# A change to a kernel

A Trainium2 kernel in raw Bass. Each change is traced through the code before it is run; then its result is given, and at the end why.

## The inputs

From the reference program:

~~~python
D_MODEL = 1024
BATCH = 1
SEQ = 1024
DEPTH = 1
DEC_BATCH = 1
DEC_SEQ = 64
PAST_LEN = 512
CHUNK = 64
Q_BLOCK = 128
N_MEM = 256
EPS = 1e-6
BRANCH_W = D_MODEL // 2
N_BRANCH = 3
SB_HEADS = 8
SB_DIM = BRANCH_W // SB_HEADS
SB_W = SB_HEADS * SB_DIM
GLA_HEADS = 4
GLA_DK = 64
GLA_DV = BRANCH_W // GLA_HEADS
GLA_K = GLA_HEADS * GLA_DK
GLA_V = GLA_HEADS * GLA_DV
GLA_RANK = 16
GLA_TAU = 16.0
MEM_HEADS = 4
MEM_DIM = BRANCH_W // MEM_HEADS
MEM_W = MEM_HEADS * MEM_DIM
SPLITS = (SB_W, SB_W, SB_W, GLA_K, GLA_K, GLA_V, GLA_RANK, GLA_V, MEM_W, N_BRANCH * D_MODEL)
IN_W = SB_W * 3 + GLA_K * 2 + GLA_V * 2 + GLA_RANK + MEM_W + N_BRANCH * D_MODEL
N_GROUPS = 4
EXPERTS_PER_GROUP = 8
N_EXPERTS = N_GROUPS * EXPERTS_PER_GROUP
TOP_K = 2
D_EXPERT = D_MODEL // 2
MOE_BLOCK = 128
kernel_name = 'hybrid_stream_sb_gla_hmoe_step'
~~~

The reference program's inputs, by name, type and shape:

~~~text
x_prompt: float32 [1, 1024, 1024]
x_sample: float32 [1, 64, 1024]
mem_prompt: float32 [1, 256, 1024]
cache_sb_k: float32 [1, 1, 512, 8, 64]
cache_sb_v: float32 [1, 1, 512, 8, 64]
state_gla: float32 [1, 1, 4, 64, 128]
cache_mem_k: float32 [1, 1, 256, 4, 128]
cache_mem_v: float32 [1, 1, 256, 4, 128]
norm_mix: float32 [1, 1024]
w_in: float32 [1, 1024, 6672]
w_gla_a2: float32 [1, 16, 256]
b_gla_a: float32 [1, 256]
gla_norm: float32 [1, 512]
norm_mem: float32 [1, 1024]
w_mem_kv: float32 [1, 1024, 1024]
w_branch: float32 [1, 3, 512, 1024]
w_out: float32 [1, 1024, 1024]
norm_ffn: float32 [1, 1024]
w_coarse: float32 [1, 1024, 4]
b_coarse: float32 [1, 4]
w_fine: float32 [1, 4, 1024, 8]
b_fine: float32 [1, 4, 8]
w_e_gate: float32 [1, 32, 1024, 512]
w_e_up: float32 [1, 32, 1024, 512]
w_e_down: float32 [1, 32, 512, 1024]
norm_final: float32 [1024]
~~~

## The kernel

This version passes the check below. Parts that the changes do not touch are left out, as marked.

~~~python
from contextlib import ExitStack
import concourse.bass as bass
from concourse import mybir
F32 = mybir.dt.float32
F32R = mybir.dt.float32r
BF16 = mybir.dt.bfloat16
I32 = mybir.dt.int32
U32 = mybir.dt.uint32
ACT = mybir.ActivationFunctionType
ALU = mybir.AluOpType
AX = mybir.AxisListType
P = 128
D = 1024
KC = D // P
SEQ, DEC = 1024, 64
T = SEQ + DEC
NT = 9
FULL = SEQ // P
GROUPS = [(0, 384), (384, 384), (768, 320)]
WIDE = [(0, 512), (512, 512), (1024, 64)]
PAST, NMEM, CH = 512, 256, 64
# ... lines 22 to 28 left out
NG, EPG, NE = 4, 8, 32
DE = 512
MAIN = 128
OVER = (2 * T) // (MAIN + 1)
SLOTS = (NE + OVER) * P
def rows_of(t):
    return P if t < FULL else DEC
class Stage(ExitStack):
# ... lines 37 to 40 left out
    def semaphore(self, name):
# ... lines 42 to 50 left out
        last = nc.tensor.matmul(out, wh, xh, start=False, stop=(i == len(parts) - 1))
    return last
def build(nc, io, stop_after=99):
    top = ExitStack()
    xp = io["x_prompt"].rearrange("b t d -> (b t) d")
    xs = io["x_sample"].rearrange("b t d -> (b t) d")
# ... lines 57 to 63 stand in the diff
        uid[0] += 1
        return nc.alloc_sbuf_tensor_at(f"{name}_{uid[0]}", shape, dt, offset=BASE + off)
    BASE = 16512
    TW = T * 4
    XH, XL = 0, KC * TW
    OS = 2 * KC * TW
    OG, OM = OS + 4 * TW, OS + 8 * TW
    RING = OS + 12 * TW
    CON = RING + 9 * 4096
# ... lines 73 to 87 left out
    def sems(ctx, prefix, names):
        return [ctx.semaphore(f"{prefix}_{n}") for n in names.split()]
# ... lines 90 to 162 left out
    with ExitStack() as own, Stage(nc) as ctx:
# ... lines 164 to 166 left out
        half = lambda t, i: t[:, 512 * i:512 * i + 512]
# ... lines 168 to 183 left out
        scored, sdone, scanned, tfilled, tcopied, used, ocopied, overlaid = sems(
# ... lines 185 to 187 left out
        block = ctx.enter_context(nc.Block())
# ... lines 189 to 197 left out
        def _(sp):
# ... lines 199 to 202 left out
            def weights(dst, c0, sem):
                for c in range(4):
                    sp.dma_start(dst[:, 2 * c:2 * c + 2, :], w_in_k[:, 2 * c:2 * c + 2, c0:c0 + BW]).then_inc(sem[c], 16)
# ... lines 206 to 271 left out
        def _(pool):
# ... lines 273 to 275 left out
            nc.gpsimd.affine_select(out=ident[:, :], in_=ident[:, :], compare_op=ALU.not_equal, fill=1.0,
                                    base=0, pattern=[[-1, P]], channel_multiplier=1)
# ... lines 278 to 764 left out
    S = at("S", [P, 19, P], F32, o2 + 6144)
# ... lines 766 to 782 left out
    G, E = [la, bs], [tt, qr]
# ... lines 784 to 791 left out
    with ExitStack() as own, Stage(nc) as ctx:
        pj2, qk, ub, ob = [own.enter_context(nc.psum_tensor(n, [P, 1024], F32)) for n in ("gproj", "gpair", "gupd", "gout")]
        QB = [qk[:, 0:512], qk[:, 512:1024], ub[:, 0:512], ub[:, 512:1024], qk[:, 0:512]]
        TB, VB = ob[:, 0:512], [ob[:, 512:1024], qk[:, 512:1024], ub[:, 0:512]]
        half = lambda t, i: t[:, 512 * i:512 * i + 512]
# ... lines 797 to 808 left out
        g_in = [g_in0, g_in1, g_in2]
        block = ctx.enter_context(nc.Block())
# ... lines 811 to 874 left out
        def _(pool):
            nc.gpsimd.memset(keep[:, :], 1.0)
            nc.gpsimd.tensor_tensor(osq[:, 0, 0:P], above[:, :], ident[:, :], ALU.add)
            for a in atm:
                nc.gpsimd.memset(a[:, :, :], 0.0)
            nc.gpsimd.memset(S[:, 0, :], 0.0)
            nc.gpsimd.memset(gvn[:, FULL, :], 0.0)
            pool.drain()
            nc.gpsimd.memset(blk(keep[:, :])[:, :, 0:1], 0.0)
            nc.gpsimd.memset(osq[0:CH, 0, CH:P], 0.0)
            pool.drain()
            nc.gpsimd.tensor_copy(cmask[:, :], osq[:, 0, 0:P])
            pool.drain()
            pool.sem_inc(consts, 1)
# ... lines 889 to 1108 left out
            def drain(j):
                b, g = units[j]
                kind, i = BLOCKS[b]
                c0, n = (0, NMEM) if kind in ("mk", "mv") else GROUPS[g]
                act.wait_ge(projected, j + 1)
                scale = 1.0
                if kind == "q":
                    if i:
                        act.wait_ge(qd_ready, 1)
                    dst, scale = qr[:, c0:c0 + n], CH ** -0.5
                elif kind == "k":
                    if i:
                        act.wait_ge(turned, 3)
                    dst = ke[:, c0:c0 + n]
                elif kind == "v":
                    vi = 3 * i + g
                    if vi >= 4:
                        act.wait_ge(turned, [3, 12][(vi - 4) // 6] + (vi - 4) % 6 + 1)
                    dst = vT[vi % 4][:, 0:n]
                elif kind == "mq":
                    dst, scale = mqT[:, c0:c0 + n], P ** -0.5
                    act.wait_ge(mnormed, 2)
                elif kind in ("mk", "mv"):
                    dst = (mkT if kind == "mk" else mvT)[:, :]
                elif kind == "gate":
                    dst = sg[g][:, 0:n]
                else:
                    if i < 2:
                        act.wait_ge(qd_ready, 2)
                        act.wait_ge(ke_ready, 2)
                    else:
                        act.wait_ge(siled, i - 1)
                    dst = G[i % 2][:, c0:c0 + n]
                nc.scalar.activation(dst, half(pj2, j % 2)[:, 0:n], ACT.Copy, scale=scale).then_inc(drained, 1)
# ... lines 1143 to 1262 left out
        def _(ve):
# ... lines 1264 to 1317 left out
            def advance(p, t):
# ... lines 1319 to 1323 left out
                for u in range(rows_of(t) // CH):
                    c = 2 * t + u
                    src, dst = (c, c + 1) if c < 16 else (17, 18)
# ... lines 1327 to 1381 left out
            def memory_head(h):
# ... lines 1383 to 1388 left out
                def scale(a):
                    r, k = (P, 2) if a < 4 else (DEC, 1)
                    ve.wait_ge(expd, 5 * h + a + 1)
                    nc.vector.reciprocal(stat[0:r, 32 + 2 * a:32 + 2 * a + k], stat[0:r, 16 + 2 * a:16 + 2 * a + k])
                    ve.drain()
                    for i in range(k):
                        last = nc.vector.tensor_scalar(pt[a % 2][0:r, i, :], pt[a % 2][0:r, i, :],
                                                       stat[0:r, 32 + 2 * a + i:33 + 2 * a + i], None, ALU.mult)
                    last.then_inc(scaled, 1)
# ... lines 1398 to 1468 left out
    psum = [top.enter_context(nc.psum_tensor(f"bank{i}", [P, 512], F32)) for i in range(8)]
    PA, PB, TB, Z0, Z1, A0, A1, OB = psum
# ... lines 1471 to 1486 left out
    nil = at("nil", [P, 256], F32, o5 + 12800)
# ... lines 1488 to 1498 left out
    hrow = lambda n, rows: hlast[0:rows, :, :] if n == FULL else mixT[0:rows, :, n * P:n * P + P]
    wide = lambda ap: ap.rearrange("p (k c) -> p k c", c=P)
# ... lines 1501 to 1504 left out
    wts = at("wts", [P, NT, 2], F32, f)
    sidx = [at("sidx", [P, NT], I32, f + 96 + 64 * k) for k in range(2)]
# ... lines 1507 to 1512 left out
    oh = at("oh", [P, 2, NT, NE], F32, f)
    rk = at("rk", [P, NT, 2], F32, f + 2304)
    eid = at("eid", [P, NT, 2], F32, f + 2400)
    lgd = at("lgd", [P, NT, NG], F32, f + 2496)
    dif = at("dif", [P, NT], F32, f + 2656)
# ... lines 1518 to 1529 left out
    ioti = at("ioti", [P, P], I32, f + 1248)
    tok = at("tok", [P, NT], I32, f + 1760)
    tokf = at("tokf", [P, NT], F32, f + 1824)
# ... lines 1533 to 1539 stand in the diff
    novi = at("novi", [P, NE], I32, f + 2912)
    pre = at("pre", [P, NE], F32, f + 3040)
    pair = at("pair", [P, NT, 2], F32, f + 3168)
    isov = at("isov", [P, NT, 2], F32, f + 3264)
    tot = at("tot", [P, NT], F32, f + 3360)
    zero32 = at("zero32", [P, NE], F32, f + 3424)
# ... lines 1546 to 1552 stand in the diff
    halves = [(kind, n, h) for m in range(NE + 1) for kind, n in (("g", m), ("u", m), ("d", m - 1))
              for h in range(2) if 0 <= n < NE]
    place = {half: q for q, half in enumerate(halves)}
    RAW, HI = 8, 6
# ... lines 1557 to 1567 left out
    e0 = OS + 49152
    xe = [at("xe", [P, D], F32, e0 + 4096 * i) for i in range(2)]
    xeh = [at("xeh", [P, KC, P], F32R, e0 + 8192 + 4096 * i) for i in range(2)]
    xel = [at("xel", [P, KC, P], F32R, e0 + 16384 + 4096 * i) for i in range(2)]
    hth = [at("hth", [P, 4, P], F32R, e0 + 24576 + 2048 * i) for i in range(2)]
# ... lines 1573 to 1579 stand in the diff
    wux = at("wux", [P, KC, DE], F32, 16384)
    wdx = at("wdx", [P, 4, D], F32, 32768)
    xex = at("xex", [P, D], F32, e0)
# ... lines 1583 to 1585 left out
    yex = at("yex", [P, D], F32, e0 + 12288)
    fours = lambda t: t[:, :].rearrange("p (k n) -> p k n", k=4)
    twos = lambda t: t[:, :].rearrange("p (k n) -> p k n", k=2)
    with Stage(nc) as ctx:
        g_in0, g_in1, b_in0, b_in1, g_high, g_low, b_high, b_low, o_high, o_low, projected, gated, branched, weighed, \
            merged, cleared = sems(ctx, "mx", "g_in0 g_in1 b_in0 b_in1 g_high g_low b_high b_low o_high o_low projected "
# ... lines 1592 to 1609 stand in the diff
        hbanks = [[PA, PB], [Z0, Z1]]
        wbr = io["w_branch"][0, :, :, :].rearrange("n (c p) d -> n p c d", p=P)
        def further(eng, body):
            eng.wait_ge(found, 1)
            many = eng.value_load(ovi[0:1, OVER:OVER + 1], min_val=0, max_val=OVER)
            with eng.If(many > 0):
                if eng.engine == nc.gpsimd.engine:
                    for k in range(2):
                        for t in range(NT):
# ... lines 1619 to 1625 stand in the diff
                            e = None
                            if eng.engine == nc.sync.engine:
                                e = eng.value_load(ovi[0:1, bass.ds(i * 2 + u, 1)], min_val=0, max_val=NE - 1)
# ... lines 1629 to 1634 stand in the diff
                    sp.wait_ge(projected, 3 * i - 6)
                c0 = C_GT + n * D + d * P
                if i >= 2:
                    sp.dma_start(graw[i % 2][:, :, :], w_in_k[:, :, c0:c0 + P]).then_inc(g_in[i % 2], 16)
                if i == LEAD - 2:
                    sp.wait_ge(branched, 6 * KC)
                    for k in range(4):
                        sp.dma_start(wor[k][:, :], io["w_out"][0, P * k:P * k + P, :]).then_inc(wo_in[k], 16)
                if i >= 2:
                    sp.wait_ge(branched, 3 * min(i, LEAD + 1) - 3)
                if i > LEAD + 1:
                    break
                sp.dma_start(braw[i % 2][:, :, :], wbr[n, :, :, d * P:(d + 1) * P]).then_inc(b_in[i % 2], 16)
            sp.wait_ge(projected, 3 * STEPS - 3)
            for k in range(4, 8):
                sp.dma_start(wor[k][:, :], io["w_out"][0, P * k:P * k + P, :]).then_inc(wo_in[k], 16)
            sp.wait_ge(branched, 3 * STEPS - 6)
            sp.dma_start(braw[1][:, :, :], wbr[2, :, :, (KC - 1) * P:KC * P]).then_inc(b_in[1], 16)
            for t in range(2):
                sp.dma_start(xt[t][:, :], xp[t * P:t * P + P, :]).then_inc(x_in[t], 16)
            for q in range(3):
                sp.dma_start(half_view(raw[q], q), half_src(q)).then_inc(loaded[q], 16)
            sp.wait_ge(branched, 3 * STEPS)
            sp.dma_start(gb[:, :], io["norm_ffn"][0, :].partition_broadcast(P)).then_inc(gain_in, 16)
# ... lines 1659 to 1666 stand in the diff
            sp.wait_ge(used, len(halves))
            def body(b, e):
                sp.wait_ge(more_down, b + 1)
                sp.sem_inc(passed, 1)
                sp.dma_start(wgx[:, :, :], wgd[bass.ds(e, 1), :, :, :].rearrange("e p k n -> (e p) k n")).then_inc(more_g, 16)
                sp.dma_start(wux[:, :, :], wud[bass.ds(e, 1), :, :, :].rearrange("e p k n -> (e p) k n")).then_inc(more_u, 16)
                sp.dma_start(wdx[:, :, :], wdd[bass.ds(e, 1), :, :, :].rearrange("e p k n -> (e p) k n")).then_inc(more_d, 16)
            further(sp, body)
        @block.gpsimd
        def _(pool):
# ... lines 1677 to 1682 left out
            pool.dma_start(br[:, 0:NG], io["b_coarse"][0, :].partition_broadcast(P)).then_inc(router_in, 16)
            pool.dma_start(br[:, NG:NG + NE],
# ... lines 1685 to 1698 stand in the diff
            nc.gpsimd.memset(eid[:, :, :], 0.0)
            nc.gpsimd.memset(lgd[:, :, :], 0.0)
            nc.gpsimd.memset(dif[:, :], 0.0)
# ... lines 1702 to 1704 left out
            nc.gpsimd.tensor_copy(iot[:, :], ioti[:, :])
# ... lines 1706 to 1734 stand in the diff
            def gate(i):
# ... lines 1736 to 1738 left out
                for g, (c0, m) in enumerate(GROUPS):
# ... lines 1740 to 1754 left out
            def project(n, half, k0, k1):
                u, rows = n % 2, rows_of(n)
# ... lines 1757 to 1773 left out
            def turn(n, parts=(0, 1)):
                rows = rows_of(n)
# ... lines 1776 to 1785 left out
            def route(n, k0=0, k1=KC):
                rows = rows_of(n)
# ... lines 1788 to 1798 left out
                if k1 == KC:
                    last.then_inc(logged, 1)
            def count(n):
                rows = rows_of(n)
                pe.wait_ge(picked, n + 1)
                nc.tensor.matmul(OB[0:rows, 64:64 + NE], above[0:rows, 0:rows], oht[0:rows, :], start=True, stop=False)
                nc.tensor.matmul(OB[0:rows, 64:64 + NE], ones[:, 0:rows], ohs[:, :], start=False, stop=True).then_inc(ranked, 1)
            def keep(count):
                for _ in range(count):
                    nc.tensor.transpose(Z0[:, 0:P], ident[:, :], ident[:, :])
# ... lines 1809 to 1817 stand in the diff
            part(1)
# ... lines 1819 to 1851 left out
            enlist(FULL)
# ... lines 1853 to 1858 stand in the diff
                pe.wait_ge(fetched[n % 2], 16 * (n // 2) + 16)
                for q in range(2):
                    if n:
                        pe.wait_ge(xlow, 2 * n - 1 + q)
# ... lines 1863 to 1866 left out
                    last.then_inc(xturned, 1)
            def up(n, kind, bank):
                if n:
                    pe.wait_ge(silued if kind == "g" else multiplied, n)
                for h in range(2):
                    q = place[kind, n, h]
                    pe.wait_ge(xlow, 2 * n + 1 + h)
                    pe.wait_ge(lowed, q + 1)
# ... lines 1875 to 1880 left out
                    last.then_inc(used, 1)
            def turn_h(n):
# ... lines 1883 to 1888 stand in the diff
                last.then_inc(gturned, 1)
            def down(n, h0=0, h1=2):
                pe.wait_ge(hlow, n + 1)
                if 0 < n < NE - 1:
                    pe.wait_ge(emptied, n)
                for h in range(h0, h1):
                    q = place["d", n, h]
                    pe.wait_ge(lowed, q + 1)
                    wh, wl = twos(hig[q % HI]), twos(low[q % RAW])
                    for c in range(2):
                        bank, cols = ([Z0, Z1] if n < NE - 1 else [PA, PB])[c], slice(c * 512, c * 512 + 512)
# ... lines 1900 to 1954 left out
        def _(act):
# ... lines 1956 to 1979 left out
            def tile_high(n):
                u, rows = n % 2, rows_of(n)
# ... lines 1982 to 1986 left out
                nc.scalar.activation(tile_h[u][:, :, 0:rows], mixT[:, :, n * P:n * P + rows], ACT.Copy).then_inc(thigh, 1)
            def norm(n):
                u, R = n % 2, slice(0, rows_of(n))
                act.wait_ge(hdone, 2 * n + 2)
                nc.scalar.activation(wide(xt[u][R, :]), hrow(n, rows_of(n)), ACT.Square, scale=D ** -0.5,
                                     accum_out=ms[R, n:n + 1]).then_inc(sq_done, 1)
                act.drain()
# ... lines 1994 to 1999 stand in the diff
                                     accum_out=partial[0:DEC, :]).then_inc(halved, 1)
            def norm_last():
                R = slice(0, DEC)
                act.wait_ge(hdone, 2 * NT)
                nc.scalar.activation(wide(xt[0][R, 512:D]), hlast[R, 4:KC, :], ACT.Square, scale=D ** -0.5,
                                     accum_out=ms[R, FULL:NT])
                act.drain()
                act.wait_ge(offset, 1)
# ... lines 2008 to 2013 left out
            def n_copy(n):
                rows = rows_of(n)
# ... lines 2016 to 2050 left out
                    sigmoid(i)
            w_high(LEAD + 1)
# ... lines 2053 to 2059 stand in the diff
            for k in range(4, 6):
                wo_split(k)
            wb_high(LEAD + 2)
            for k in range(6, KC):
                wo_split(k)
            tile_high(0)
# ... lines 2066 to 2087 stand in the diff
                    nc.scalar.activation(xeh[n % 2][:, 4 * q:4 * q + 4, :].rearrange("p a b -> p (a b)"),
                                         [A0, A1][q][:, :], ACT.Copy).then_inc(xhigh, 1)
            def silu(n):
                act.wait_ge(used, place["g", n, 1] + 1)
                if n >= 2:
                    act.wait_ge(gturned, n - 1)
                nc.scalar.activation(gl[n % 2][:, :], PA[:, :], ACT.Silu).then_inc(silued, 1)
            def h_high(n):
                act.wait_ge(gturned, n + 1)
# ... lines 2097 to 2120 stand in the diff
                if n < NE:
                    split_high(q0 + 4)
# ... lines 2123 to 2133 left out
                if 0 < n < NE:
                    split_high(q0 + 8)
                    split_high(q0 + 9)
                    if n == NE - 1:
                        h_high(n)
# ... lines 2139 to 2160 stand in the diff
                u = i % 2
                ve.wait_ge(g_high, i - 1)
# ... lines 2163 to 2191 left out
            def tile_low(n):
                u, rows = n % 2, rows_of(n)
# ... lines 2194 to 2225 left out
            def choose(n):
                R, rows = slice(0, rows_of(n)), rows_of(n)
# ... lines 2228 to 2254 left out
                for k in range(2):
                    nc.vector.tensor_scalar(oh[R, k, n, :], iot[R, 0:NE], eid[R, n, k:k + 1], None, ALU.is_equal)
                ve.drain()
# ... lines 2258 to 2264 stand in the diff
                nc.vector.tensor_tensor(prod[R, :, :], OB[R, 64:64 + NE].unsqueeze(1).to_broadcast([rows, 2, NE]),
                                        oh[R, :, n, :], ALU.mult)
                nc.vector.tensor_tensor(ohs[R, :], ohs[R, :], oht[R, :], ALU.add).then_inc(taken, 1)
                ve.drain()
                nc.vector.tensor_reduce(rk[R, n, :], prod[R, :, :], AX.X, ALU.add)
# ... lines 2270 to 2272 left out
                last.then_inc(placed, 1)
# ... lines 2274 to 2313 left out
            for n in range(NT):
# ... lines 2315 to 2318 left out
                    norm(n - 1)
# ... lines 2320 to 2335 stand in the diff
            last_gain(1)
# ... lines 2337 to 2345 stand in the diff
                    ab = lambda t: t[:, 4 * q:4 * q + 4, :].rearrange("p a b -> p (a b)")
                    nc.vector.tensor_tensor(ab(xel[n % 2]), [A0, A1][q][:, :], ab(xeh[n % 2]).bitcast(F32),
                                            ALU.subtract).then_inc(xlow, 1)
            def h_low(n):
                ve.wait_ge(hhigh, n + 1)
                ab = lambda t: t[:, :, :].rearrange("p a b -> p (a b)")
                nc.vector.tensor_tensor(ab(htl[n % 2]), TB[:, :], ab(hth[n % 2]).bitcast(F32), ALU.subtract).then_inc(hlow, 1)
            def multiply(n):
                ve.wait_ge(silued, n + 1)
                ve.wait_ge(used, place["u", n, 1] + 1)
# ... lines 2356 to 2374 stand in the diff
                nc.vector.tensor_scalar(nov[:, :], nov[:, :], 0.0, None, ALU.max)
            def order():
                nc.vector.tensor_tensor_scan(inc[:, :], nov[:, :], zero32[:, :], 0.0, ALU.add, ALU.add)
# ... lines 2378 to 2429 left out
            def body(b, e):
# ... lines 2431 to 2434 left out
                nc.vector.tensor_tensor(glx[:, :], glx[:, :], PB[:, :], ALU.mult).then_inc(more_mult, 1)
# ... lines 2436 to 2473 stand in the diff
                act.drain()
# ... lines 2475 to 2499 stand in the diff
_INS = ["x_prompt", "x_sample", "mem_prompt", "cache_sb_k", "cache_sb_v", "state_gla", "cache_mem_k", "cache_mem_v",
        "norm_mix", "w_in", "w_gla_a2", "b_gla_a", "gla_norm", "norm_mem", "w_mem_kv", "w_branch", "w_out",
        "norm_ffn", "w_coarse", "b_coarse", "w_fine", "b_fine", "w_e_gate", "w_e_up", "w_e_down", "norm_final"]
# ... lines 2503 to 2508 left out
    arrays, io = {}, {}
# ... lines 2510 to 2512 left out
        io[name] = nc.dram_tensor(f"in_{name}_dram", a.shape, _mybir.dt.from_np(a.dtype), kind="ExternalInput").ap()
# ... lines 2514 to 2518 left out
~~~

## The check

Each version is built for the chip and then run in the instruction-level simulator with its race detector on. The run must end, and the outputs must be finite and agree with the reference within bounds. A version can fail by a data race, a semaphore race, a deadlock, NaN or inf, wrong values, a read of memory that it has not written, or a refusal by the build. The simulator fills memory that was never written with NaN and refuses most reads of bytes that still belong to an earlier tile.

## Change 1, to the kernel above

~~~diff
--- before.py
+++ after.py
@@ -57,7 +57,8 @@
     w_in = io["w_in"][0, :, :]
     w_in_k = w_in.rearrange("(k p) n -> p k n", p=P)
     htd = nc.dram_tensor("ffn_rows", (T, D), F32).ap()
-    ysd = nc.dram_tensor("expert_rows", (SLOTS, D), F32).ap()
+    acc = nc.dram_tensor("token_rows", (T + P, D), F32).ap()
+    slot_w = nc.dram_tensor("slot_weight", (SLOTS + 2 * P, 1), F32).ap()
     slot_tok = nc.dram_tensor("slot_token", (SLOTS + 2 * P, 1), I32).ap()
     uid = [0]
     def at(name, shape, dt, off):
@@ -1533,7 +1534,8 @@
     prod = at("prod", [P, 2, NE], F32, f + 1888)
     ms = at("ms", [P, NT], F32, f + 2144)
     rms = at("rms", [P, NT], F32, f + 2208)
-    zfill = at("zfill", [P, SLOTS // P + 2], I32, f + 2272)
+    spare = at("spare", [P, OVER], I32, f + 2272)
+    nought = at("nought", [P, OVER], F32, f + 2400)
     cnt = at("cnt", [P, NE], F32, f + 2528)
     inc = at("inc", [P, NE], F32, f + 2656)
     nov = at("nov", [P, NE], F32, f + 2784)
@@ -1546,7 +1548,7 @@
     cmp = at("cmp", [P, OVER, NE], F32, f + 3552)
     assert f + 3552 + 4 * OVER * NE <= CON
     which = [at("which", [P, 2, P], F32, OS + 49152 + 1024 * i) for i in range(2)]
-    tokoh = [at("tokoh", [P, 2, NE], F32, OS + 51200 + 256 * i) for i in range(2)]
+    tokoh = [at("tokoh", [P, 2, 2 * NE], F32, OS + 51200 + 512 * i) for i in range(2)]
     wgd = io["w_e_gate"][0, :, :, :].rearrange("e (p k) n -> e p k n", p=P)
     wud = io["w_e_up"][0, :, :, :].rearrange("e (p k) n -> e p k n", p=P)
     wdd = io["w_e_down"][0, :, :, :].rearrange("e (p k) n -> e p k n", p=P)
@@ -1573,7 +1575,11 @@
     htl = [at("htl", [P, 4, P], F32R, e0 + 28672 + 2048 * i) for i in range(2)]
     assert e0 + 32768 <= f
     toks = at("toks", [P, NE], I32, f + 32)
+    miss = at("miss", [P, NE], F32, f + 160)
     tcur = at("tcur", [P, 1], I32, f + 288)
+    slotw = at("slotw", [P, NE], F32, CON + 3904)
+    empty = at("empty", [P, 1], F32, CON + 4032)
+    wcur = at("wcur", [P, 1], F32, CON + 4064)
     ye = [at("ye", [P, D], F32, o5 + 4096 * i) for i in range(2)]
     gl = [at("gl", [P, DE], F32, o5 + 8192 + 2048 * i) for i in range(2)]
     wgx = at("wgx", [P, KC, DE], F32, 0)
@@ -1592,18 +1598,18 @@
                                    "gated branched weighed merged cleared")
         wo_in = sems(ctx, "wo", "0 1 2 3 4 5 6 7")
         router_in, gain_in, wo_high, wo_low, x0, x1, thigh, tlow, mixed, hdone, sq_done, rooted, ndone, hturned, ncopied, \
-            logged, picked, ranked, taken, placed, listed, filled, consts, kept0, kept1, expd, counted, found, again, halved, offset, gained, lastcopied = sems(
+            logged, picked, ranked, taken, placed, listed, filled, consts, kept0, kept1, expd, counted, found, again, halved, offset, gained, lastcopied, hkept, scaled, portioned = sems(
                 ctx, "rt", "router_in gain_in wo_high wo_low x0 x1 thigh tlow mixed hdone sq_done rooted ndone hturned ncopied "
                 "logged picked ranked taken placed listed filled consts kept0 kept1 expd counted found again halved offset "
-                "gained lastcopied")
-        named, f0, f1, xturned, xhigh, xlow, used, high, lowed, silued, multiplied, gturned, hhigh, hlow, emptied, s0, s1, lefthalf, halfout, \
+                "gained lastcopied hkept scaled portioned")
+        named, f0, f1, xturned, xhigh, xlow, used, high, lowed, silued, multiplied, gturned, hhigh, hlow, emptied, added, cleanx, lefthalf, \
             *loaded = sems(ctx, "x", "named f0 f1 xturned xhigh xlow used high lowed silued multiplied gturned hhigh hlow "
-                           "emptied s0 s1 lefthalf halfout " + " ".join(f"l{i}" for i in range(RAW)))
+                           "emptied added cleanx lefthalf " + " ".join(f"l{i}" for i in range(RAW)))
         more_t, more_in, more_g, more_u, more_d, more_turned, more_copied, more_hidden, more_silued, more_mult, more_hturned, \
             more_hcopied, more_down, more_read, more_out, passed = sems(
                 ctx, "o", "t in g u d turned copied hidden silued mult hturned hcopied down read out passed")
         g_in, b_in, x_in, kept = [g_in0, g_in1], [b_in0, b_in1], [x0, x1], [kept0, kept1]
-        fetched, stored = [f0, f1], [s0, s1]
+        fetched = [f0, f1]
         block = ctx.enter_context(nc.Block())
         branch = [o_sb, o_gla, o_mem]
         gbanks, bbanks = [PA, PB, TB], [Z0, Z1, A0]
@@ -1619,7 +1625,9 @@
                             r = rows_of(t)
                             eng.indirect_dma_start(slot_tok, bass.IndirectOffsetOnAxis(ap=sidx[k][0:r, t:t + 1], axis=0),
                                                    tok[0:r, t:t + 1], None).then_inc(again, 16)
-                    eng.wait_ge(again, 16 * 2 * NT)
+                            eng.indirect_dma_start(slot_w, bass.IndirectOffsetOnAxis(ap=sidx[k][0:r, t:t + 1], axis=0),
+                                                   wts[0:r, t, k:k + 1], None).then_inc(again, 16)
+                    eng.wait_ge(again, 16 * 4 * NT)
                 with eng.Fori(0, OVER // 2) as i:
                     for u in range(2):
                         with eng.If(many > i * 2 + u):
@@ -1629,6 +1637,8 @@
                             body(i * 2 + u, e)
         @block.sync
         def _(sp):
+            def h_store(n, sem):
+                sp.dma_start(wide(acc[n * P:n * P + rows_of(n), :]), hrow(n, rows_of(n))).then_inc(sem, 16)
             for i in range(STEPS):
                 n, d = divmod(i, KC)
                 if i > 2:
@@ -1659,8 +1669,14 @@
             for t in range(2, NT):
                 sp.wait_ge(sq_done, t - 1)
                 sp.dma_start(xt[t % 2][0:rows_of(t), :], xp[t * P:t * P + P, :] if t < FULL else xs[:, :]).then_inc(x_in[t % 2], 16)
+                h_store(t - 2, hkept)
+            sp.wait_ge(hdone, 2 * FULL)
+            h_store(FULL - 1, hkept)
             sp.wait_ge(mixed, 2 * NT)
             for q in range(3, len(halves)):
+                if q == RAW:
+                    sp.wait_ge(hdone, 2 * NT)
+                    h_store(FULL, hkept)
                 if q >= RAW:
                     sp.wait_ge(used, q - RAW + 1)
                 sp.dma_start(half_view(raw[q % RAW], q), half_src(q)).then_inc(loaded[q % RAW], 16)
@@ -1685,14 +1701,14 @@
                            io["b_fine"][0, :, :].rearrange("g e -> (g e)").partition_broadcast(P)).then_inc(router_in, 16)
             nc.gpsimd.memset(nil[:, :], 0.0)
             pool.drain()
-            with pool.Fori(0, OVER) as b:
-                dst = ysd[bass.ds(b * P + NE * P, P), :].rearrange("p (a c) -> p a c", c=256)
-                pool.dma_start(dst, nil[:, :].unsqueeze(1).to_broadcast([P, D // 256, 256])).then_inc(cleared, 16)
-            pool.wait_ge(cleared, 16 * OVER)
+            pool.dma_start(acc[T:T + P, :].rearrange("p (a c) -> p a c", c=256),
+                           nil[:, :].unsqueeze(1).to_broadcast([P, D // 256, 256])).then_inc(cleared, 16)
+            pool.wait_ge(cleared, 16)
             pool.wait_ge(merged, 3 * STEPS)
             nc.gpsimd.iota(ioti[:, :], [[1, P]], base=0, channel_multiplier=0)
             nc.gpsimd.iota(tok[:, :], [[P, NT]], base=0, channel_multiplier=1)
-            nc.gpsimd.memset(zfill[:, :], 0)
+            nc.gpsimd.iota(spare[:, :], [[0, OVER]], base=T, channel_multiplier=1)
+            nc.gpsimd.memset(nought[:, :], 0.0)
             nc.gpsimd.memset(oh[:, :, :, :], 0.0)
             nc.gpsimd.memset(ohs[:, :], 0.0)
             nc.gpsimd.memset(rk[:, :, :], 0.0)
@@ -1706,29 +1722,57 @@
             nc.gpsimd.tensor_copy(tokf[:, :], tok[:, :])
             pool.drain()
             pool.sem_inc(consts, 1)
-            pool.dma_start(slot_tok.rearrange("(p a) one -> p (a one)", p=P), zfill[:, :]).then_inc(filled, 16)
+            pages = slice(NE * P, SLOTS)
+            with nc.allow_non_contiguous_dma(reason="an index for each place of the overflow pages, once"):
+                pool.dma_start(slot_tok[pages, :].rearrange("(a p) one -> p (a one)", p=P), spare[:, :]).then_inc(filled, 16)
+            pool.dma_start(slot_w[pages, :].rearrange("(p a) one -> p (a one)", p=P), nought[:, :]).then_inc(filled, 16)
             for t in range(NT):
                 r = rows_of(t)
                 pool.wait_ge(ndone, t + 1)
                 pool.dma_start(htd[t * P:t * P + r, :], nrow[t % 2][0:r, :]).then_inc(kept[t % 2], 16)
             pool.wait_ge(kept[0], 16 * 5)
             pool.wait_ge(kept[1], 16 * 4)
-            pool.wait_ge(filled, 16)
+            pool.wait_ge(filled, 32)
+            def add_rows(n):
+                pool.wait_ge(emptied, n + 1)
+                if n:
+                    pool.wait_ge(added, 16 * n)
+                else:
+                    pool.wait_ge(hkept, 16 * NT)
+                pool.indirect_dma_start(acc, bass.IndirectOffsetOnAxis(ap=toks[:, n:n + 1], axis=0), ye[n % 2][:, :], None,
+                                        compute_op=ALU.add).then_inc(added, 16)
             pool.wait_ge(named, 1)
             for n in range(NE):
                 if n >= 2:
                     pool.wait_ge(xturned, 2 * n - 2)
+                if n < 2:
+                    nc.gpsimd.memset(xe[n][:, :], 0.0).then_inc(cleanx, 1)
+                    pool.wait_ge(cleanx, n + 1)
                 pool.indirect_dma_start(xe[n % 2][:, :], None, htd,
-                                        bass.IndirectOffsetOnAxis(ap=toks[:, n:n + 1], axis=0)).then_inc(fetched[n % 2], 16)
+                                        bass.IndirectOffsetOnAxis(ap=toks[:, n:n + 1], axis=0),
+                                        bounds_check=T - 1, oob_is_err=False).then_inc(fetched[n % 2], 16)
+                if n >= 4:
+                    add_rows(n - 4)
+            for n in range(NE - 4, NE):
+                add_rows(n)
             pool.wait_ge(xturned, 2 * NE)
+            pool.wait_ge(added, 16 * NE)
             def body(b, e):
                 pool.wait_ge(more_down, b + 1)
                 pool.sem_inc(passed, 1)
                 pool.dma_start(tcur[:, :], slot_tok[bass.ds(b * P + NE * P, P), :]).then_inc(more_t, 16)
-                pool.wait_ge(more_t, 16 * b + 16)
+                pool.dma_start(wcur[:, :], slot_w[bass.ds(b * P + NE * P, P), :]).then_inc(more_t, 16)
+                pool.wait_ge(more_t, 32 * b + 32)
                 pool.sem_inc(passed, 1)
                 pool.indirect_dma_start(xex[:, :], None, htd,
-                                        bass.IndirectOffsetOnAxis(ap=tcur[:, :], axis=0)).then_inc(more_in, 16)
+                                        bass.IndirectOffsetOnAxis(ap=tcur[:, :], axis=0),
+                                        bounds_check=T - 1, oob_is_err=False).then_inc(more_in, 16)
+                pool.wait_ge(more_read, b + 2)
+                pool.sem_inc(passed, 1)
+                pool.indirect_dma_start(acc, bass.IndirectOffsetOnAxis(ap=tcur[:, :], axis=0), yex[:, :], None,
+                                        compute_op=ALU.add).then_inc(more_out, 16)
+                pool.wait_ge(more_out, 16 * b + 16)
+                pool.sem_inc(passed, 1)
             further(pool, body)
         @block.tensor
         def _(pe):
@@ -1809,9 +1853,17 @@
             def enlist(n):
                 rows = rows_of(n)
                 pe.wait_ge(placed, n + 1)
+                cols = slice(0, 2 * NE if n < FULL else NE)
                 for k in range(2):
-                    last = nc.tensor.matmul(TB[:, 0:NE], which[n % 2][0:rows, k, :], tokoh[n % 2][0:rows, k, :],
-                                            start=(n == 0 and k == 0), stop=(n == FULL and k == 1), skip_group_check=True)
+                    last = nc.tensor.matmul(TB[:, cols], which[n % 2][0:rows, k, :], tokoh[n % 2][0:rows, k, cols],
+                                            start=(n == 0 and k == 0), stop=False, skip_group_check=True)
+                last.then_inc(listed, 1)
+            def enlist_weights():
+                pe.wait_ge(portioned, NT)
+                pe.wait_ge(named, 1)
+                for k in range(2):
+                    last = nc.tensor.matmul(TB[:, NE:2 * NE], which[FULL % 2][0:DEC, k, :], tokoh[FULL % 2][0:DEC, k, NE:2 * NE],
+                                            start=False, stop=(k == 1), skip_group_check=True)
                 last.then_inc(listed, 1)
             gate(1)
             part(0)
@@ -1853,6 +1905,7 @@
             pe.wait_ge(taken, NT)
             nc.tensor.matmul(OB[:, 0:NE], ones[:, :], ohs[:, :], start=True, stop=True).then_inc(counted, 1)
             keep(16)
+            enlist_weights()
             pe.wait_ge(kept[0], 16 * 5)
             keep(12)
             def turn_x(n):
@@ -1883,6 +1936,8 @@
                 pe.wait_ge(multiplied, n + 1)
                 if n:
                     pe.wait_ge(hlow, n)
+                else:
+                    pe.wait_ge(scaled, 1)
                 for k in range(4):
                     last = nc.tensor.transpose(TB[:, k * P:(k + 1) * P],
                                                gl[n % 2][:, :].rearrange("p (c k) -> p k c", k=4)[:, k, :], ident[:, :])
@@ -1994,6 +2049,11 @@
                 nc.scalar.activation(rms[R, n:n + 1], ms[R, n:n + 1], ACT.Ln, bias=eps[R, :])
                 act.drain()
                 nc.scalar.activation(rms[R, n:n + 1], rms[R, n:n + 1], ACT.Exp, scale=-0.5).then_inc(rooted, 1)
+            def exponents(n):
+                R = slice(0, rows_of(n))
+                act.wait_ge(picked, n + 1)
+                nc.scalar.activation(lgd[R, n, :], lgd[R, n, :], ACT.Exp, accum_out=tot[R, n:n + 1])
+                nc.scalar.activation(dif[R, n:n + 1], dif[R, n:n + 1], ACT.Exp).then_inc(expd, 1)
             def half_square():
                 act.wait_ge(hdone, 2 * FULL + 1)
                 nc.scalar.activation(wide(xt[0][0:DEC, 0:512]), hlast[0:DEC, 0:4, :], ACT.Square, scale=D ** -0.5,
@@ -2053,7 +2113,7 @@
             wb_high(LEAD + 1)
             sigmoid(LEAD)
             w_high(LEAD + 2)
-            act.wait_ge(cleared, 16 * OVER)
+            act.wait_ge(cleared, 16)
             sigmoid(LEAD + 1)
             sigmoid(LEAD + 2)
             nc.scalar.preload_act_table_set("natural_log_exp_and_others")
@@ -2066,22 +2126,22 @@
             for n in range(NT + 1):
                 if 1 <= n < NT:
                     norm(n - 1)
+                if 2 <= n < NT:
+                    exponents(n - 2)
                 if n + 1 < NT:
                     tile_high(n + 1)
                 if n >= 1:
                     n_copy(n - 1)
                 if n == FULL:
                     half_square()
+                    exponents(FULL - 1)
                 if n == NT:
                     norm_last()
                 if n == 4 or n == 5:
                     split_high(n - 4)
             split_high(2)
+            exponents(FULL)
             split_high(3)
-            act.wait_ge(logged, NT)
-            act.wait_ge(placed, NT)
-            nc.scalar.activation(lgd[:, :, :], lgd[:, :, :], ACT.Exp)
-            nc.scalar.activation(dif[:, :], dif[:, :], ACT.Exp).then_inc(expd, 1)
             def x_high(n):
                 for q in range(2):
                     act.wait_ge(xturned, 2 * n + q + 1)
@@ -2097,24 +2157,21 @@
                 nc.scalar.activation(hth[n % 2][:, :, :].rearrange("p a b -> p (a b)"), TB[:, :], ACT.Copy).then_inc(hhigh, 1)
             def out(n):
                 if n >= 2:
-                    act.wait_ge(stored[n % 2], 16 * (n // 2))
+                    act.wait_ge(added, 16 * (n - 1))
+                else:
+                    act.wait_ge(scaled, 1)
                 act.wait_ge(used, place["d", n, 1] + 1)
                 for half in range(2):
-                    last = nc.scalar.activation(ye[n % 2][:, half * 512:half * 512 + 512], [Z0, Z1][half][:, :], ACT.Copy)
+                    last = nc.scalar.activation(ye[n % 2][:, half * 512:half * 512 + 512], [Z0, Z1][half][:, :], ACT.Copy,
+                                                scale=slotw[:, n:n + 1])
                 last.then_inc(emptied, 1)
-                act.wait_ge(emptied, n + 1)
-                act.dma_start(ysd[n * P:(n + 1) * P, :], ye[n % 2][:, :]).then_inc(stored[n % 2], 16)
             def last_out():
                 n = NE - 1
-                act.wait_ge(stored[n % 2], 16 * (n // 2))
+                act.wait_ge(added, 16 * (n - 1))
                 act.wait_ge(lefthalf, 1)
-                nc.scalar.activation(ye[n % 2][:, 0:512], PA[:, :], ACT.Copy).then_inc(halfout, 1)
-                act.wait_ge(halfout, 1)
-                act.dma_start(ysd[n * P:(n + 1) * P, 0:512], ye[n % 2][:, 0:512]).then_inc(stored[0], 16)
+                nc.scalar.activation(ye[n % 2][:, 0:512], PA[:, :], ACT.Copy, scale=slotw[:, n:n + 1])
                 act.wait_ge(used, len(halves))
-                nc.scalar.activation(ye[n % 2][:, 512:D], PB[:, :], ACT.Copy).then_inc(emptied, 1)
-                act.wait_ge(emptied, NE)
-                act.dma_start(ysd[n * P:(n + 1) * P, 512:D], ye[n % 2][:, 512:D]).then_inc(stored[1], 16)
+                nc.scalar.activation(ye[n % 2][:, 512:D], PB[:, :], ACT.Copy, scale=slotw[:, n:n + 1]).then_inc(emptied, 1)
             x_high(0)
             for n in range(NE + 1):
                 q0 = place["g", n, 0] if n < NE else place["d", NE - 1, 0]
@@ -2139,22 +2196,16 @@
                     out(n - 1)
             last_out()
             act.sem_inc(more_read, 1)
-            act.sem_inc(more_out, 16)
             def body(b, e):
                 act.wait_ge(more_hidden, b + 1)
                 nc.scalar.activation(glx[:, :], PA[:, :], ACT.Silu).then_inc(more_silued, 1)
                 act.wait_ge(more_down, b + 2)
+                act.wait_ge(more_t, 32 * b + 32)
                 for half in range(2):
-                    last = nc.scalar.activation(yex[:, half * 512:half * 512 + 512], [Z0, Z1][half][:, :], ACT.Copy)
+                    last = nc.scalar.activation(yex[:, half * 512:half * 512 + 512], [Z0, Z1][half][:, :], ACT.Copy,
+                                                scale=wcur[:, :])
                 last.then_inc(more_read, 1)
-                act.wait_ge(more_read, b + 2)
-                act.sem_inc(passed, 1)
-                act.dma_start(ysd[bass.ds(b * P + NE * P, P), :], yex[:, :]).then_inc(more_out, 16)
-                act.wait_ge(more_out, 16 * b + 32)
-                act.sem_inc(passed, 1)
             further(act, body)
-            act.wait_ge(s0, 16 * (NE // 2) + 16)
-            act.wait_ge(s1, 16 * (NE // 2))
         @block.vector
         def _(ve):
             def w_low(i):
@@ -2258,7 +2309,20 @@
                 nc.vector.tensor_tensor(oht[R, :], oh[R, 0, n, :], oh[R, 1, n, :], ALU.add).then_inc(picked, 1)
                 if n >= 2:
                     ve.wait_ge(listed, n - 1)
-                nc.vector.tensor_scalar(tokoh[n % 2][R, :, :], oh[R, :, n, :], tokf[R, n:n + 1], None, ALU.mult)
+                nc.vector.tensor_scalar(tokoh[n % 2][R, :, 0:NE], oh[R, :, n, :], tokf[R, n:n + 1], None, ALU.mult)
+            def weights(n):
+                R = slice(0, rows_of(n))
+                ve.wait_ge(expd, n + 1)
+                nc.vector.scalar_tensor_tensor(out=wts[R, n, 0:1], in0=dif[R, n:n + 1], scalar=1.0, in1=tot[R, n:n + 1],
+                                               op0=ALU.add, op1=ALU.mult)
+                ve.drain()
+                nc.vector.reciprocal(wts[R, n, 0:1], wts[R, n, 0:1])
+                ve.drain()
+                nc.vector.tensor_tensor(wts[R, n, 1:2], wts[R, n, 0:1], dif[R, n:n + 1], ALU.mult)
+                ve.drain()
+                for k in range(2):
+                    last = nc.vector.tensor_scalar(tokoh[n % 2][R, k, NE:2 * NE], oh[R, k, n, :], wts[R, n, k:k + 1], None, ALU.mult)
+                last.then_inc(portioned, 1)
             def take(n):
                 R, rows = slice(0, rows_of(n)), rows_of(n)
                 ve.wait_ge(ranked, n + 1)
@@ -2320,16 +2384,21 @@
                 if n + 1 < NT:
                     tile_low(n + 1)
                 if n >= 2:
+                    weights(n - 2)
                     take(n - 2)
                 residual(n, 0)
                 if n == 5 or n == 6:
                     split_low(n - 5)
                 if n == 1:
                     ve.wait_ge(consts, 1)
+                    nc.vector.tensor_scalar(tokf[:, :], tokf[:, :], 1.0, None, ALU.add)
+                    ve.drain()
+                    nc.vector.tensor_scalar(empty[:, :], tokf[:, 0:1], float(T), None, ALU.add)
                 if n:
                     choose(n - 1)
             add_eps()
             last_gain(0)
+            weights(FULL - 1)
             take(FULL - 1)
             residual(FULL, 1)
             last_copy()
@@ -2337,9 +2406,15 @@
             choose(FULL)
             take(FULL)
             ve.wait_ge(listed, NT)
-            nc.vector.tensor_copy(toks[:, :], TB[:, 0:NE]).then_inc(named, 1)
+            nc.vector.tensor_scalar(miss[:, :], TB[:, 0:NE], 0.0, empty[:, :], ALU.is_equal, ALU.mult)
+            ve.drain()
+            nc.vector.scalar_tensor_tensor(out=toks[:, :], in0=TB[:, 0:NE], scalar=-1.0, in1=miss[:, :],
+                                           op0=ALU.add, op1=ALU.add).then_inc(named, 1)
+            weights(FULL)
             split_low(2)
             split_low(3)
+            ve.wait_ge(listed, NT + 1)
+            nc.vector.tensor_copy(slotw[:, :], TB[:, NE:2 * NE]).then_inc(scaled, 1)
             def x_low(n):
                 for q in range(2):
                     ve.wait_ge(xhigh, 2 * n + q + 1)
@@ -2356,19 +2431,13 @@
                 nc.vector.tensor_tensor(gl[n % 2][:, :], gl[n % 2][:, :], PB[:, :], ALU.mult).then_inc(multiplied, 1)
             def overflow():
                 ve.wait_ge(counted, 1)
-                ve.wait_ge(expd, 1)
                 nc.vector.tensor_copy(cnt[:, :], OB[:, 0:NE])
-                nc.vector.tensor_reduce(tot[:, :], lgd[:, :, :], AX.X, ALU.add)
-                nc.vector.tensor_scalar(pair[:, :, 0], dif[:, :], 1.0, None, ALU.add)
                 ve.drain()
                 nc.vector.tensor_scalar(cnt[:, :], cnt[:, :], -1.0, None, ALU.add)
-                nc.vector.tensor_tensor(tot[:, :], tot[:, :], pair[:, :, 0], ALU.mult)
                 ve.drain()
                 nc.vector.tensor_copy(novi[:, :], cnt[:, :])
-                nc.vector.reciprocal(wts[:, :, 0], tot[:, :])
                 ve.drain()
                 nc.vector.tensor_scalar(novi[:, :], novi[:, :], 7, None, ALU.arith_shift_right)
-                nc.vector.tensor_tensor(wts[:, :, 1], wts[:, :, 0], dif[:, :], ALU.mult)
                 ve.drain()
                 nc.vector.tensor_copy(nov[:, :], novi[:, :])
                 ve.drain()
@@ -2436,38 +2505,34 @@
                 ve.wait_ge(more_hturned, b + 1)
                 nc.vector.tensor_copy(htx[:, :, :].rearrange("p a b -> p (a b)"), TB[:, :]).then_inc(more_hcopied, 1)
             further(ve, body)
-    ya = [at("ya", [P, D], F32, OS + 8192 * i) for i in range(NT)]
-    yb = [at("yb", [P, D], F32, OS + 8192 * i + 4096) for i in range(NT)]
+    ya = [at("ya", [P, D], F32, OS + 4096 * i) for i in range(NT)]
     yo = [at("yo", [P, D], F32, 4096 * i) for i in range(NT)]
     gf = at("gf", [P, D], F32, 36864)
     junk = at("junk", [P, D], F32, 40960)
     with Stage(nc) as ctx:
-        g_in, summed, rooted, finished, stored, *ys_ = sems(
-            ctx, "z", "g_in summed rooted finished stored " + " ".join(f"y{t}" for t in range(NT)))
+        g_in, rooted, finished, stored, *ys_ = sems(
+            ctx, "z", "g_in rooted finished stored " + " ".join(f"y{t}" for t in range(NT)))
         block = ctx.enter_context(nc.Block())
         yp = io["out0"].rearrange("b t d -> (b t) d")
         ysm = io["out1"].rearrange("b t d -> (b t) d")
         @block.sync
         def _(sp):
-            sp.dma_start(gf[:, :], io["norm_final"].partition_broadcast(P)).then_inc(g_in, 16)
+            for t in range(NT):
+                r = rows_of(t)
+                sp.dma_start(ya[t][0:r, :], acc[t * P:t * P + r, :]).then_inc(ys_[t], 16)
+                if t == 0:
+                    sp.dma_start(gf[:, :], io["norm_final"].partition_broadcast(P)).then_inc(g_in, 16)
             for t in range(NT):
                 r = rows_of(t)
                 sp.wait_ge(finished, t + 1)
                 sp.dma_start(yp[t * P:t * P + r, :] if t < FULL else ysm[:, :], yo[t][0:r, :]).then_inc(stored, 16)
             sp.wait_ge(stored, 16 * NT)
-        @block.gpsimd
-        def _(pool):
-            for t in range(NT):
-                r = rows_of(t)
-                for k, dst in enumerate((ya, yb)):
-                    pool.indirect_dma_start(dst[t][0:r, :], None, ysd,
-                                            bass.IndirectOffsetOnAxis(ap=sidx[k][0:r, t:t + 1], axis=0)).then_inc(ys_[t], 16)
         @block.scalar
         def _(act):
             nc.scalar.preload_act_table_set("natural_log_exp_and_others")
             for t in range(NT):
                 R = slice(0, rows_of(t))
-                act.wait_ge(summed, t + 1)
+                act.wait_ge(ys_[t], 16)
                 nc.scalar.activation(junk[R, :], ya[t][R, :], ACT.Square, scale=D ** -0.5, accum_out=stat[R, t:t + 1])
                 act.drain()
                 nc.scalar.activation(stat[R, 16 + t:17 + t], stat[R, t:t + 1], ACT.Ln, bias=eps[R, :])
@@ -2475,25 +2540,13 @@
                 nc.scalar.activation(stat[R, 32 + t:33 + t], stat[R, 16 + t:17 + t], ACT.Exp, scale=-0.5).then_inc(rooted, 1)
         @block.vector
         def _(ve):
-            def add(t):
+            ve.wait_ge(g_in, 16)
+            for t in range(NT):
                 r = rows_of(t)
-                ve.wait_ge(ys_[t], 32)
-                nc.vector.scalar_tensor_tensor(out=wide(ya[t][0:r, :]), in0=wide(ya[t][0:r, :]), scalar=wts[0:r, t, 0:1],
-                                               in1=hrow(t, r), op0=ALU.mult, op1=ALU.add)
-                ve.drain()
-                nc.vector.scalar_tensor_tensor(out=ya[t][0:r, :], in0=yb[t][0:r, :], scalar=wts[0:r, t, 1:2],
-                                               in1=ya[t][0:r, :], op0=ALU.mult, op1=ALU.add).then_inc(summed, 1)
-            def scale(t):
-                r = rows_of(t)
+                ve.wait_ge(ys_[t], 16)
                 ve.wait_ge(rooted, t + 1)
                 nc.vector.scalar_tensor_tensor(out=yo[t][0:r, :], in0=ya[t][0:r, :], scalar=stat[0:r, 32 + t:33 + t],
                                                in1=gf[0:r, :], op0=ALU.mult, op1=ALU.mult).then_inc(finished, 1)
-            ve.wait_ge(g_in, 16)
-            for t in range(NT + 1):
-                if t < NT:
-                    add(t)
-                if t >= 1:
-                    scale(t - 1)
     top.close()
 _OUTS = [(1, 1024, 1024), (1, 64, 1024), (1, 1, 1024, 8, 64), (1, 1, 1024, 8, 64), (1, 1, 4, 64, 128),
          (1, 1, 256, 4, 128), (1, 1, 256, 4, 128), (1, 1, 64, 8, 64), (1, 1, 64, 8, 64), (1, 1, 4, 64, 128)]
~~~

### Trace

1. Hunks in order.
- DRAM: `ysd` goes; `acc` (T+P rows) and `slot_w` arrive.
- SBUF: `zfill` becomes `spare` and `nought`. `tokoh` widens to [P, 2, 64], 512 bytes each. `miss`, `slotw`, `empty`, `wcur` are new. `yb` goes, and `ya` is packed at 4096 steps.
- Semaphores: `hkept`, `scaled`, `portioned`, `added`, `cleanx` are new; `s0`, `s1`, `halfout`, `summed` go.
- `further`: a second scatter of `wts` into `slot_w`; the wait becomes 64*NT.
- sync: `h_store` writes residual rows to `acc`.
- pool: one clear of the spare rows of `acc`, fills of the overflow pages, a memset of `xe[0]`/`xe[1]`, bounded gathers, `add_rows` with accumulate, and an accumulate in the overflow body.
- PE: `enlist` takes 64 columns for n < FULL; new `enlist_weights`; `turn_h(0)` waits for `scaled`.
- ACT: `exponents` per tile; `out` scales by `slotw` and stores nothing.
- vector: `weights(n)` per tile, token+1 encoding, `miss`, `toks`, `slotw`.
- last stage: reads `acc`, no gathers.

2. Sizes. OVER = 2176 // 129 = 16 and SLOTS = 48*128 = 6144. `spare` covers f+2272..2336, `nought` f+2400..2464, and `cnt` starts at 2528, so these fit the room of the old `zfill`. `miss` covers f+160..288 and ends where `tcur` begins. Its older neighbours, and those at CON+3904, are in omitted lines.

3. Token encoding. `tokf` becomes 128t+p+1 and, after a drain, `empty` = T+p+1. A filled slot sums to tok+1, and -1 gives tok. An empty slot has sum 0, so `toks` = -1 + T+p+1 = T+p. Values run to 1215 and `acc` has 1216 rows, in bounds. Are the destinations unique in one scatter? The Trainium skill's DMA page says a repeated index loses addends. One expert lists a token once and the spare rows differ by partition, so they are unique. The overflow pages get `spare`, also T+p, with p inner under "(a p)".

4. Successive accumulates hit the same token row. `add_rows(n)` waits `added` ≥ 16n before it issues: n=0 waits `hkept` 144, n=1 waits 16, n=31 waits 496. Each waits for every earlier one, so full counts order them. `hkept`: t=2..8 stores rows 0..6, then tile 7, then tile 8 at q==8, nine stores, 144. That matches.

5. Deadlock around `added`? `out(2)` waits `added` 16, from `add_rows(0)`, issued after gather 4, which waits `xturned` 6, i.e. `turn_x(2)`. `add_rows(0)` waits `emptied` 1 from `out(0)`, which waits only `scaled`. `out(31)`, as `last_out`, waits 16*30 = 480, reached by `add_rows(29)`, which waits `emptied` 30. No cycle among the printed lines.

6. ACT and vector loop. At n=2 ACT does `norm(1)`, then `exponents(0)`, waiting for `picked` 1, raised by `choose(0)` at vector n=1. Vector at n=2 runs `weights(0)` waiting for `expd` 1. At n=8 `exponents(7)` waits `picked` 8, raised at the end of vector iteration 8; it stands after `half_square`, which needs `residual(8,0)`, placed earlier. `weights(7)` after the loop waits `expd` 8. `exponents(FULL)` waits `picked` 9 from `choose(FULL)`, after which vector goes on to `take(FULL)`. These waits all get satisfied.

7. `tokoh` reuse between tiles. `weights(n)` follows `choose(n)`, which waits `listed` n-1, so `enlist(n-2)` has finished with that buffer. For n < FULL, `weights(n)` precedes `take(n)` in the vector queue, and `placed` is raised by the latter; `enlist(n)` waits for it. Both column halves are then in place.

8. Last tile. `enlist(8)` uses columns 0:32 of `tokoh[0]` and `which[0]`. Vector then waits `listed` 9 and writes `toks`, raising `named` to 1. Only after that does it run `weights(FULL)`, whose instruction writes `tokoh[0][R, k, 32:64]` and raises `portioned` to 9. PE runs `enlist_weights`: `pe.wait_ge(portioned, NT)`, `pe.wait_ge(named, 1)`, then two matmuls with `which[FULL % 2][0:DEC, k, :]` and `tokoh[FULL % 2][0:DEC, k, NE:2 * NE]`. FULL % 2 = 0, so buffers `which[0]` and `tokoh[0]` must stay alive past `named`.

9. Who else owns those bytes after `named`? `which[0]` is at OS+49152..50176, `which[1]` to 51200, `tokoh[0]` at 51200..51712, `tokoh[1]` to 52224. `e0 = OS + 49152` and `xe[0]` is at e0 with 4096 bytes, OS+49152..53248. It covers all four. In the earlier version every reader of `which` and `tokoh` had finished before `named`, because vector waited `listed` NT first.

10. What does pool wait for before writing `xe[0]`? After `kept` 80 and 64 and `filled` 32 it has `pool.wait_ge(named, 1)`. For n=0 the branch `n >= 2` is skipped, and the next instruction is `nc.gpsimd.memset(xe[n][:, :], 0.0).then_inc(cleanx, 1)`, all 128 partitions, followed by the gather into `xe[0]`. No wait on `portioned`, on `listed` 10 or on `scaled` stands there. The first pool instruction waiting for anything later than `named` is gather 2, on `xturned`.

11. Is there an indirect order? PE reaches `enlist_weights` after `counted` and `keep(16)`, and it waits `portioned` 9, raised after `named` by the vector chain of `weights(FULL)`: several instructions with drains, themselves waiting on `expd` 9. Pool's memset needs only `named`. So the memset of partitions 0..63 is unordered against the vector write of `tokoh[0]` columns 32:64, and against the PE reads of both `which[0]` and `tokoh[0]`. Engines run independently and only semaphores order them. The likely timing also puts the memset over a live `which[0]`, so decode-tile weights would come out zero or replaced by gathered rows; the race itself comes first.

12. Remaining places, briefly. The PSUM group in TB: `start` is set only at n=0, k=0, and later matmuls accumulate. `enlist_weights` on TB waits for `named`, so vector's reads for `toks` are over. `slotw` is copied after `listed` 10, and `turn_h(0)` waits `scaled` before overwriting TB. In the overflow body the gather skips spare rows and leaves older `xex` bytes, with weight 0 from `nought`; pool waits `more_out` 16b+16 each pass. The final stage reads `acc` after pool's `added` 512.

13. Weighing. Indices, counts and accumulate order hold. The fault is the `xe[0]` memset and gather released by `named` while `weights(FULL)` and `enlist_weights` still use `tokoh[0]` and `which[0]` at the same addresses. No printed line orders them, on any schedule. Wrong routing weights for the last tile would be a consequence, met later than the detector's report. The forecast is a data race in SBUF.

Verdict before the run: it fails with a data race (chance of passing: 5 in 100).

### Result

The version failed with a data race.

~~~text
RaceCondition: Single-core race (core 0)
WRITE(xe_297_7390) without proper synchronization with prior op READ(which_271_7364) which is PE instruction #6928, but this WRITE is only synchronized with PE instructions through #6910.
Prior Instruction I-12053 :  PE Matmult wait:S[x_named]>=1 out=[dt.float32@bank2_set+32:[[512, 128], [1, 32]]] in=[dt.float32@tokoh_273_7366_set+32:[[128, 64], [1, 32]], dt.float32@which_271_7364_set:[[256, 64], [1, 128]]] start_tensor_calc=False stop_tensor_calc=False tile_size=(64, 128) tile_position=(0, 0) 
Current Instruction I-8064 :  PL Memset wait:S[x_named]>=1 out=[dt.float32@xe_297_7390_set:[[1024, 128], [1, 1024]]] mode=Const constant=0  update:S[x_cleanx]++1
~~~

## Trying a fix

Step 10 of the trace found this fault. The message's WRITE is Pool's memset of `xe[0]` after `x_named`. Its prior READ of `which_271` is PE #6928, the first `enlist_weights` matmul, beyond #6910. Pool must wait for `listed` at `NT + 1`, which also covers the `tokoh` write.

~~~diff
--- before.py
+++ after.py
@@ -1743,4 +1743,5 @@
                                         compute_op=ALU.add).then_inc(added, 16)
             pool.wait_ge(named, 1)
+            pool.wait_ge(listed, NT + 1)
             for n in range(NE):
                 if n >= 2:
~~~

Nine `enlist` calls and `enlist_weights` raise `listed` to 10. The last increment follows both matmuls, which themselves waited for `portioned` 9, so the memset and gather follow every use of `which[0]` and `tokoh[0]`. Neither `weights(FULL)` nor `enlist_weights` waits for a gather, so no cycle shows, and no increment of `listed` is printed beyond 10. The remaining risk is a second fault among the many new addresses and accumulates that the race hid; it weighs little. Chance of passing: 87 in 100.

The patched version passed the check.

The run confirms that the wait on `listed` removes the race and leaves no second fault that the check reports; the patched version was not run on a chip. It cures the fault. It gives up running the first clear and gather, and those of `xe[1]`, which that wait also holds, beside the decode tile's weights. "Pool must wait for `listed`" is too strong: `scaled` at 1, raised after `listed` 10, would order it too.

## Why change 1 failed

The rule that decides the case is that engines share only semaphore order, from the architecture page of the Trainium skill.

Before the change, `named` was enough: vector waited for `listed` at NT before raising it, and nothing used `which` or `tokoh` afterwards.

A chip would be exposed as well: the memset or the gather can overwrite live operands and spoil the decode tile's weights (not run).

The trace in hindsight. The forecast was right, and by the true cause. Steps 8 to 11 decided it.

Step 5 is false in "which waits only `scaled`": `out(0)` also has `act.wait_ge(used, place["d", n, 1] + 1)`, here `used` ≥ 10.

Step 10 is false in "The first pool instruction waiting for anything later than `named` is gather 2": `pool.wait_ge(cleanx, n + 1)` comes first, though Pool's own memset meets it.

Step 11's "likely timing" is a guess. Step 2 is too broad in "Its older neighbours": `toks`, at `f + 32` with 128 bytes, is printed and ends at f+160, where `miss` begins. It left the other neighbours of `miss` and those of CON+3904 open; they are unchanged in the patched version, which passed, as are the accumulate order and the routing encoding.

To carry over. When a change adds late users of a buffer that overlaps another by address, check that the semaphore releasing the second buffer is raised after the new last write and read, not only after the old ones.
